# A change to a kernel

A Trainium2 kernel in Tile. Each change is traced through the code before it is run; then its result is given, and at the end why.

## The inputs

From the reference program:

~~~python
D_MODEL = 1024
BATCH = 1
SEQ = 256
DEPTH = 2
GRID_W = 64
CTX_LEN = 256
D_CONV = 512
CONV_K = 31
D_SSD = 512
SSD_HEADDIM = 64
SSD_HEADS = D_SSD // SSD_HEADDIM
SSD_GROUPS = 2
SSD_STATE = 128
SSD_CONV_K = 5
SSD_CHUNK = 128
D_BC = SSD_GROUPS * SSD_STATE
D_XBC = D_SSD + 2 * D_BC
D_MIX = D_CONV + D_SSD
D_IN = 2 * D_CONV + D_SSD + D_XBC + 2 * SSD_HEADS
MOE_GROUPS = 4
MOE_PER_GROUP = 4
N_EXPERTS = MOE_GROUPS * MOE_PER_GROUP
MOE_TOPK = 2
EXPERT_FF = 256
RMS_EPS = 1e-6
LN_EPS = 1e-5
DEPTH_2 = 4
CHUNK = 64
N_MIXERS = 3
EPS = 1e-6
N_FOX = (DEPTH_2 + 2) // 3
N_S5 = (DEPTH_2 + 1) // 3
N_POOL = DEPTH_2 // 3
FOX_HEADS = 16
FOX_HEAD_DIM = D_MODEL // FOX_HEADS
Q_BLOCK = 128
FOX_IN = 3 * D_MODEL + FOX_HEADS
FORGET_BIAS_CENTER = 3.0
S5_GROUP = 16
S5_GROUPS = D_MODEL // S5_GROUP
S5_STATE = 64
S5_DT_MIN = 1e-3
S5_DT_MAX = 1e-1
POOL_WINDOWS = (2, 4, 8, 16)
POOL_GROUPS = len(POOL_WINDOWS)
POOL_WIDTH = D_MODEL // POOL_GROUPS
F32 = jnp.float32
def setup_inputs(seed=0):
    out = dict(first_inputs(seed))
    for name, value in second_inputs(seed + 1).items():
        if name != "x":
            out[name + "_2"] = value
    return out
def setup_inputs(seed=0):
    import zlib
    import numpy as np
    out = dict(_drawn_inputs(seed))
    spreads = {}
    factors = {'g_mix': 3.019,
     'conv_ln_g': 5.606,
     'conv_ln_b': 5.427,
     'ssd_conv_b': 7.797,
     'd_skip': 64.0,
     'ssd_norm_g': 8.363,
     'b_router_group': 39.857,
     'b_router_expert': 27.828,
     's5_a_re_2': 64.0,
     's5_b_re_2': 2.92,
     's5_b_im_2': 2.849,
     's5_c_re_2': 2.9,
     's5_c_im_2': 2.858,
     'pool_b_2': 8.0,
     'g_ffn': 4.906,
     'conv_b': 2.727}
    for name, (base, spread) in spreads.items():
        noise = np.random.default_rng([zlib.crc32(name.encode()), seed]).standard_normal(out[name].shape)
        drawn = base * np.exp(spread * noise) if base else spread * noise
        out[name] = jnp.asarray(drawn.astype(out[name].dtype))
    for name, factor in factors.items():
        out[name] = (out[name] * factor).astype(out[name].dtype)
    return out
~~~

## The kernel

This version passes the check below. Parts that the changes do not touch are left out, as marked.

~~~python
from contextlib import ExitStack
import concourse.bass as bass
import concourse.tile as tile
from concourse import mybir
from concourse._compat import with_exitstack
F32 = mybir.dt.float32
F32R = mybir.dt.float32r
I32 = mybir.dt.int32
BF16 = mybir.dt.bfloat16
AF = mybir.ActivationFunctionType
ALU = mybir.AluOpType
AX = mybir.AxisListType
PSUM = bass.MemoryType.PSUM
P = 128
D = 1024
KC = D // P
T = 256
# ... lines 18 to 22 left out
N_EXP = 16
class Net:
    def __init__(self, ctx, tc, inp, out):
# ... lines 26 to 28 left out
        self.dp = ctx.enter_context(tc.tile_pool(name="scratch", bufs=1, space=bass.MemoryType.DRAM))
# ... lines 30 to 32 left out
    def mm3(self, out, wh, wl, xh, xl, start, stop):
        self.mm(out, wh, xh, start, False)
        self.mm(out, wh, xl, False, False)
        self.mm(out, wl, xh, False, stop)
    def split(self, hi, lo, src, lo_eng=None):
        self.nc.scalar.activation(hi, src, AF.Copy)
        (lo_eng or self.nc.vector).tensor_tensor(lo, src, hi.bitcast(F32), op=ALU.subtract)
    def wpool(self, c, raw, w):
        self.wp = c.enter_context(self.tc.tile_pool(name="weights", bufs=1))
        self.wbufs = raw, w
    def raw(self, src, a, n):
        r = self.wp.tile([P, a, n], F32, name="raw", tag="raw", bufs=self.wbufs[0])
        self.nc.sync.dma_start(r, src)
        return r
    def piece(self, src, shape, lo_eng=None, pool=None):
        p, n = pool or (self.wp, self.wbufs[1])
        wh = p.tile([P] + shape, F32R, name="wh", tag="wh", bufs=n)
        wl = p.tile([P] + shape, F32R, name="wl", tag="wl", bufs=n)
        self.split(wh, wl, src, lo_eng)
        return wh, wl
# ... lines 53 to 92 left out
    def rstd(self, r, ps, n, eps=0):
        self.nc.scalar.activation(r, ps, AF.Sqrt, bias=self.eps[:, eps:eps + 1], scale=1.0 / n)
# ... lines 95 to 113 left out
                    self.tmp = c2.enter_context(tc.tile_pool(name="tmp", bufs=1))
# ... lines 115 to 158 left out
    def ada(self, l):
# ... lines 160 to 162 left out
        raw = [None]
        def prep(u):
            g, half, q = u // 4, u // 2 % 2, u % 2
            if q == 0:
                raw[0] = self.raw(w[:, 4 * half:4 * half + 4, 512 * g:512 * g + 512], 4, 512)
            r = raw[0][:, 2 * q:2 * q + 2]
            return r if l else self.piece(r, [2, 512], nc.gpsimd if u >= 16 or u % 3 == 1 else None)
        def turn(b, a0, a1):
            pv = self.PV[l]
            pt = self.pm.tile([P, 4, P], F32, name="adat", tag=self.mmtag)
            for j in range(4):
                nc.tensor.transpose(pt[:, j], rows[:, j], self.ident)
            pt = pt.rearrange("p j (a r) -> p a j r", r=32)
            o = AD[:, 16 * b:16 * b + 16].rearrange("p (a j) s -> p a j s", j=4)
            for a in range(a0, a1):
                nc.vector.tensor_tensor(o[:, a], pt[:, a, :, 0:2], pv["b_ada"][:, 16 * b + 4 * a:16 * b + 4 * a + 4, None].to_broadcast([P, 4, 2]), op=ALU.add)
            if l == 0:
                nc.vector.tensor_tensor(o, o, pt[:, :, :, 2:4], op=ALU.add)
            if b != 1 and a0 == 0:
                n, at, gn = (0, 8, "g_mix") if b == 0 else (1, 32, "g_ffn")
                nc.vector.scalar_tensor_tensor(A[:, n], AD[:, at:at + 8], 1.0, pv[gn][:, :, None].to_broadcast([P, 8, 2]),
                                               op0=ALU.add, op1=ALU.mult)
        ready = ps = None
        for u in range(48):
            cur = ready or prep(u)
# ... lines 188 to 191 left out
            for kk in range(2):
                k = 2 * (u % 4) + kk
                if l:
                    self.mm(ps[0:2], self.sc2[:, k], cur[:, kk], k == 0, k == 7)
                else:
                    self.mm(ps, self.sc4[:, k], cur[0][:, kk], k == 0, False)
                    self.mm(ps, self.sc4[:, k], cur[1][:, kk], False, k == 7)
            if u % 4 == 3:
                a, n = u // 4 % 4, 2 if l else 4
                nc.scalar.activation(rows[32 * a:32 * a + n], ps[0:n].rearrange("p (j n) -> p j n", j=4), AF.Copy)
            if u == 39 and l:
                self.turns.append((turn, 2, 0, 2))
            elif u % 16 == 15:
                self.turns.append((turn, u // 16, 2 if u == 47 and l else 0, 4))
# ... lines 206 to 210 left out
    def fill(self, n, hold=False):
        for m in range(n):
            self.hold = hold and m == n - 1
            for g in self.adag:
                if next(g, self) is not self:
# ... lines 216 to 227 left out
    def ssq_end(self):
        r = self.rs1 = self.rsn[:, :self.ssn * T]
        self.nc.scalar.activation(r, self.ssq, AF.Sqrt, bias=self.eps[:, 0:1], scale=1.0 / D)
        self.nc.vector.reciprocal(r, r)
    def modulated(self, l, which, streams, out_f=None, each=None, xs=None):
# ... lines 233 to 236 left out
        for k in range(KC):
            t = self.tmp.tile([P, n], F32, name="nrm", tag="t2", bufs=self.t2b)
            f = self.tmp.tile([P, n], F32, name="nrmf", tag="t2", bufs=self.t2b) if out_f is None else out_f[:, k, :n]
            for s in range(streams):
                sl = slice(s * T, s * T + T)
                shift, scale = self.vec(l, 3 * which, k, s), self.A[l][:, which, k, s:s + 1]
                (nc.gpsimd if s else nc.vector).tensor_tensor(t[:, sl], self.hs[s][:, k], r[:, sl], op=ALU.mult)
                if s:
                    nc.scalar.activation(f[:, sl], t[:, sl], AF.Identity, bias=shift, scale=scale)
                else:
                    nc.vector.tensor_scalar(f[:, sl], t[:, sl], scale, shift, op0=ALU.mult, op1=ALU.add)
# ... lines 248 to 253 left out
    def mixer(self, l):
        nc, i = self.nc, self.i
        last = l == 1
        NS = 1 if last else 2
        NX = T * NS
        win = i["w_in"][l].rearrange("(k p) n -> p k n", p=P)
        wdr = self.raw(i[f"vec{l}"][:, VEC:VEC + KC * 16].rearrange("p (k n) -> p k n", k=KC), KC, 16)
        wd = self.wp.tile([P, KC, 32], F32R, name="wd32", tag="wh", bufs=self.wbufs[1])
        self.split(wd[:, :, 0:16], wd[:, :, 16:32], wdr)
        rug = [self.raw(win[:, :, at:at + 256], KC, 256) for at in (0, 512)]
        w0 = [self.piece(r[:, :, 0:P], [KC, P]) for r in rug]
        p0 = [self.pm.tile([P, NX], F32, name="proj", tag="mm") for _ in range(2)]
        pt = self.pm.tile([32, 4 * P], F32, name="tmw", tag="mm")
        def first(k, xh, xl):
            self.mm(pt, wd[:, k], xh[:, k], k == 0, False)
            self.mm(pt, wd[:, k], xl[:, k], False, k == KC - 1)
            for q in range(2):
                self.mm3(p0[q], w0[q][0][:, k], w0[q][1][:, k], xh[:, k, :NX], xl[:, k, :NX], k == 0, k == KC - 1)
# ... lines 272 to 276 left out
        bc = lambda t: t[:, None, :].to_broadcast([P, 4, 16])
# ... lines 278 to 280 left out
        nc.vector.tensor_tensor(dt, pd[:, :, 0:16], bc(pv["dtb"]), op=ALU.add)
        nc.vector.tensor_tensor(dt, dt, pd[:, :, 16:32], op=ALU.add)
        self.softplus(dt, dt, [4, 16])
        nc.vector.tensor_tensor(dta, dt, bc(a), op=ALU.mult)
        l0 = [True] + 35 * [False]
        def proj(wh, wl, n):
            ps = self.pm.tile([P, n], F32, name="proj", tag="mm")
            for k in range(KC):
                if k in (2, 6) and not last:
                    self.fill(1, l0.pop())
                self.mm3(ps, wh[:, k], wl[:, k], xh[:, k, :n], xl[:, k, :n], k == 0, k == KC - 1)
# ... lines 292 to 294 left out
        def conv(n):
            while n and convs:
                if next(convs[0], self) is self:
# ... lines 298 to 302 left out
        for c in range(4):
            b = c % 2
            if c == 2:
                rug = [self.raw(win[:, :, at:at + 256], KC, 256) for at in (256, 768)]
            pu, pg = p0 if c == 0 else [proj(*self.piece(r[:, :, b * P:b * P + P], [KC, P], nc.gpsimd if False else None), NX) for q, r in enumerate(rug)]
# ... lines 308 to 312 left out
        for a in range(4):
            r = self.raw(win[:, :, 1536 + 256 * a:1792 + 256 * a], KC, 256)
            for b in range(2):
                c = 2 * a + b
                ns = 1 if last and c >= 6 else 2
                ps = proj(*self.piece(r[:, :, b * P:b * P + P], [KC, P], nc.gpsimd if last else None), ns * T)
# ... lines 319 to 322 left out
        for a in range(2):
            r = self.raw(win[:, :, 1024 + 256 * a:1280 + 256 * a], KC, 256)
            for b in range(2):
                ps = proj(*self.piece(r[:, :, b * P:b * P + P], [KC, P], nc.gpsimd if last else None), NX)
# ... lines 327 to 344 left out
        ws, ps = {}, {}
        def wout(m, k0, k1):
            if k0 == 0:
                if m % 2 == 0:
                    ws["raw"] = self.raw(wo[:, :, P * m:P * m + 256], KC, 256)
                ws[m] = self.piece(ws["raw"][:, :, m % 2 * P:m % 2 * P + P], [KC, P])
                ps[m] = self.pm.tile([P, NX], F32, name="wout", tag="mm")
            for k in range(k0, k1):
                self.mm3(ps[m], ws[m][0][:, k], ws[m][1][:, k], mh[:, k, :NX], ml[:, k, :NX], k == 0, k == KC - 1)
# ... lines 354 to 380 left out
    def softplus(self, out, x, shape, pool=None):
# ... lines 382 to 385 left out
        nc.scalar.activation(e, e, AF.Exp, scale=-1.0)
# ... lines 387 to 443 left out
    def conv5(self, l, c, ps, xbc, ns):
# ... lines 445 to 448 left out
        nc.scalar.activation(xr[:, :, 2:T + 2], ps.rearrange("p (s t) -> p s t", s=ns), AF.Copy)
# ... lines 450 to 455 left out
    def conv_norm(self, l, cz, NX):
# ... lines 457 to 462 left out
        nc.scalar.activation(mu, pm, AF.Copy, scale=1.0 / 512)
# ... lines 464 to 466 left out
        ps = self.pm.tile([P, NX], F32, name="ssq", tag="mm")
# ... lines 468 to 475 left out
        self.rstd(r, ps, 512, eps=1)
# ... lines 477 to 480 left out
        for c in range(4):
            nc.scalar.activation(cz[:, c, :NX], cz[:, c, :NX], AF.Silu, bias=pv["ln_b"][:, c:c + 1], scale=pv["ln_g"][:, c:c + 1])
    def decays(self, dta, NS):
        nc, tmp, pm = self.nc, self.tmp, self.pm
        def parts(t, src):
            nc.gpsimd.memset(t.bitcast(F32), 0.0)
            nc.scalar.activation(t[0:16], src, AF.Copy)
# ... lines 488 to 509 left out
        for q in range(2):
            nc.scalar.activation(cols[:, q], pc[:, q], AF.Copy, scale=1.0 if q else -1.0)
# ... lines 512 to 520 left out
    def ssd(self, l, xbc, xdt, cz, dt, dta, rows, NS, ssq, conv, cnorm):
        nc, pv, tmp, pm = self.nc, self.PV[l], self.tmp, self.pm
# ... lines 523 to 530 left out
        def states():
            pw = pm.tile([P, 2, 16], F32, name="pw", tag="mm")
            self.mm(pw[:, 0, 0:8], self.GT, dta[:, 2, 0:8], True, False)
            self.mm(pw[:, 0, 0:8], self.ones, dta[:, 3, 0:8], False, False)
            self.mm(pw[:, 1, 0:8], self.GT, dta[:, 3, 0:8], False, False)
            self.mm(pw[:, 0, 8:16], self.LT, dta[:, 2, 8:16], False, False)
            self.mm(pw[:, 1, 8:16], self.LT, dta[:, 3, 8:16], False, False)
            self.mm(pw[:, 1, 8:16], self.ones, dta[:, 2, 8:16], False, True)
            wst = tmp.tile([P, 2, 16], F32, name="wst")
            nc.scalar.activation(wst, pw, AF.Exp)
            nc.vector.tensor_tensor(wst, wst, dt[:, 2:4], op=ALU.mult)
            yield
            for j in (2, 3):
                pt = pm.tile([P, 512], F32, name="ptx", tag="mm")
                js = slice(j * P, j * P + P)
                for c in range(4):
                    nc.tensor.transpose(pt[:, c * P:c * P + P], xbc[:, c, js], self.ident)
                for d in range(2):
                    nc.vector.tensor_tensor(hd(xw[:, j - 2, d]), hd(pt), wst[:, j - 2, 8 * d:8 * d + 8, None].to_broadcast([P, 8, 64]), op=ALU.mult)
                pb = pm.tile([P, 2, P], F32, name="ptb", tag="mm")
                for g in range(2):
                    nc.tensor.transpose(pb[:, g], xbc[:, 4 + g, js], self.ident)
                nc.scalar.activation(bt[:, j - 2], pb, AF.Copy)
                yield
            for d in range(2):
                ph = pm.tile([P, 512], F32, name="ph", tag="mm")
                for g in range(2):
                    gs = slice(g * T, g * T + T)
                    for j in range(2):
                        self.mm(ph[:, gs], bt[:, j, g], xw[:, j, d, gs], j == 0 and g == 0, j == 1)
                nc.scalar.activation(h0[:, d], ph, AF.Copy)
                yield
# ... lines 563 to 572 left out
        def carry(c):
# ... lines 574 to 576 left out
            for e in range(2):
# ... lines 578 to 582 left out
                nc.scalar.activation(eA[hs], pA[hs], AF.Copy)
# ... lines 584 to 611 left out
                pys[s, c] = pm.tile([P, T], F32, name="py", tag="mm")
# ... lines 613 to 623 left out
        live, n, before = [], 0, states()
# ... lines 625 to 627 left out
        while todo or live or later:
            if todo:
                live.insert(0, head(n, *todo.pop(0)))
            live = [g for g in live if next(g, self) is not self]
            while sums:
                sums.pop(0)()
            if next(before, self) is self and later:
# ... lines 635 to 653 left out
    def moe_dram(self, c, NT):
        dr = self.dr = c.enter_context(self.tc.tile_pool(name="edram", bufs=1, space=bass.MemoryType.DRAM))
        self.yd = dr.tile([2 * NT, D], F32, name="yd")
        self.ods = dr.tile([NT, N_EXP], I32, name="od"), dr.tile([NT, N_EXP], F32, name="wd")
        return dr
    def zero_rows(self):
# ... lines 660 to 662 left out
        for a in range(8):
            self.nc.gpsimd.dma_start(y[a], z[:, None, :].to_broadcast([P, D // T, T]))
# ... lines 665 to 668 left out
    def moe0(self, cap):
        nc, tc = self.nc, self.tc
        NS, NT, TC = 2, 2 * T, 4
        with ExitStack() as c2:
            self.t2b = 3
            tmp = self.tmp = c2.enter_context(tc.tile_pool(name="etmp", bufs=1))
            td = self.dr.tile([NT, D], F32, name="td")
            pe = self.pm = c2.enter_context(tc.tile_pool(name="pe", bufs=1, space=PSUM))
            self.mmtag, self.pxb = "py", 2
            ws = self.moe_weights(0)
# ... lines 679 to 682 left out
            early = [self.raw(w[0], KC, 256) for w in ws[:2]]
# ... lines 684 to 690 left out
            xy = self.b16("xy", F32, [P, 4, D])
# ... lines 692 to 699 left out
            def weighted(e):
                wcol = self.slot[3][2][:cap, e % 4:e % 4 + 1]
                def put(py):
                    py = py.rearrange("p a b -> p (a b)")
                    if e % 2 == 0:
                        hl[e // 2] = self.b16("yhl", F32R, [P, 2, 2, D])
                    y = hl[e // 2][:, e % 2]
                    nc.scalar.activation(y[:cap, 0], py[:cap], AF.Copy, scale=wcol)
                    nc.vector.scalar_tensor_tensor(y[:cap, 1], py[:cap], wcol, y[:cap, 0].bitcast(F32), op0=ALU.mult, op1=ALU.subtract)
                return put
            def residual(m, s, ps, last=False):
# ... lines 711 to 713 left out
                else:
                    t = tmp.tile([P, T], F32, name="res", tag="t2", bufs=self.t2b)
                    nc.scalar.activation(t, ps, AF.Copy, scale=self.vec(0, 5, m, s))
                    nc.gpsimd.tensor_tensor(o, o, t, op=ALU.add)
            def written(s):
                y = self.yd.rearrange("(j p k) d -> j p k d", p=P, k=2)
                for j in range(2):
                    nc.sync.dma_start(yt[:, j], y[2 * s + j])
                    for b in range(2):
                        bs = slice(512 * b, 512 * b + 512)
                        nc.gpsimd.tensor_tensor(yt[:, j, 0, bs], yt[:, j, 0, bs], yt[:, j, 1, bs], op=ALU.add)
            def added(e0):
                for m in range(KC):
# ... lines 727 to 730 left out
                    for j in range(2 if e0 == 12 else 0):
                        self.mm(px[:, T + j * P:T + j * P + P], yt[:, j, 0, m * P:m * P + P], self.ident, False, True)
# ... lines 733 to 735 left out
            pend = None
            for e in range(N_EXP + 1):
                if e < N_EXP:
                    if e == 0:
                        with tc.issue_after(self.placed.ins):
                            self.fill(1)
                        next(slots)
                    gather(e)
                    if e == 0:
                        with tc.issue_after(self.slotted.ins):
                            self.fill(1, True)
                        next(slots)
                        over = self.overflow(cap, TC, r, tmp, pe)
                        yt = self.b16("yt", F32, [P, 2, 2, D])
                    if e % 4 == 1:
                        next(slots, None)
                    gh, gl = self.gathered(xy[:, e % 2], gt[:, e % 2], cap, pe)
                    _, sidx, wcol, _, _ = self.slot[e // 4]
                    q = slice(e % 4, e % 4 + 1)
                    put = self.scattered(xy[:, 2 + e % 2], cap, wcol[:, q], sidx[:, q], NT) if e < 12 else weighted(e)
                    cur = self.expert(gh, gl, cap, [w[e] for w in ws], tmp, pe, put, early=None if e else early, spare=yt if 0 < e < 12 and e % 2 == 0 else None)
                if e == 0:
                    next(cur)
                    self.overflowed(over, TC, NT, xh, xl, ws, tmp, pe, lambda j: xy[:, 2 + j % 2],
                                    (yt[:, 0].rearrange("p k d -> p (k d)"), *(gt[:, 1, q].rearrange("p k n -> p (k n)") for q in range(2))))
                pend = self.expert_step(cur if e < N_EXP else None, pend, e == 0)
                if e == 10:
                    self.one_hots(cap, NT, tmp)
                if e == 13:
                    written(0)
                if e == 14:
                    for m in range(KC):
                        px = pe.tile([P, T], F32, name="px", tag="px", bufs=2)
                        for j in range(2):
                            nc.tensor.transpose(px[:, j * P:j * P + P], yt[:, j, 0, m * P:m * P + P], self.ident)
                        residual(m, 0, px)
                    written(1)
                if e == 16:
                    for _ in added(12):
                        pass
            self.ssq, self.ssn = pe.tile([P, NT], F32, name="ssq", tag="gu", bufs=2), NS
# ... lines 777 to 793 left out
    def expert_step(self, cur, pend, begun):
        for g in (cur, pend, cur, pend)[begun:]:
            if g is not None:
                next(g, None)
        return cur
    def overflowed(self, over, TC, NT, xh, xl, ws, tmp, pe, y, raw):
        nc, tc = self.nc, self.tc
        od, wd = self.ods
        with tc.If(over > 0):
            with tc.For_i(0, N_EXP, 1) as e:
# ... lines 804 to 807 left out
                one = [a[bass.ds(e, 1)].rearrange("a p k f -> p (a k) f") for a in ws]
                for j in range(TC):
                    js = slice(j * P, j * P + P)
                    for _ in self.expert(xh[:, :, js], xl[:, :, js], P, one, tmp, pe,
                                         self.scattered(y(j), P, wc[:, j:j + 1], oc[:, j:j + 1], NT), raw):
                        pass
    def moe1(self, cap):
        nc, tc = self.nc, self.tc
        NT, TC, G = T, 2, 4
        with ExitStack() as c2, ExitStack() as c3:
# ... lines 818 to 831 left out
            ws = self.moe_weights(1)
            y0 = tmp.tile([P, D], F32, name="y", tag="y", bufs=2)
# ... lines 834 to 859 left out
            def turned(e):
# ... lines 861 to 865 left out
                nc.scalar.activation(o[:cap], pt[:cap], AF.Copy)
# ... lines 867 to 872 left out
            rare = tmp.tile([P, 2 * D], F32, name="raw0"), tmp.tile([P, D], F32R, name="wh0"), tmp.tile([P, D], F32R, name="wl0")
            acc, ohts = [], []
            def added(e):
                wcol = self.slot[3][2][:cap, e % 4:e % 4 + 1]
                def put(py):
                    py = py.rearrange("p a b -> p (a b)")
                    y = self.b8("yhl").rearrange("p k t -> p (k t)").rearrange("p (a d) -> p a d", a=2)
                    nc.scalar.activation(y[:cap, 0], py[:cap], AF.Copy, scale=wcol)
                    nc.vector.scalar_tensor_tensor(y[:cap, 1], py[:cap], wcol, y[:cap, 0].bitcast(F32), op0=ALU.mult, op1=ALU.subtract)
                    def part(m):
                        for q in range(2):
                            self.mm(acc[m], y[:cap, q, m * P:m * P + P], ohts[e % 4][:cap], e == 12 and q == 0 and m % 2 == 0, e == 15 and q == 1)
                    if e < 15:
                        for m in range(KC):
                            part(m)
                    else:
                        self.tail(acc, part, tmp, pe)
                return put
            pend = None
            for e in range(N_EXP + 1):
                if e < N_EXP:
                    g, n = divmod(e, G)
# ... lines 895 to 897 left out
                    if e < 12:
                        _, sidx, wcol, _, _ = self.slot[g]
                        q = slice(n, n + 1)
                        put = self.scattered(tmp.tile([P, D], F32, name="y", tag="y", bufs=2), cap, wcol[:, q], sidx[:, q], NT)
                    else:
                        put = added(e)
                    es = slice(n * cap, n * cap + cap)
                    cur = self.expert(gts[g][:, 0, :, es], gts[g][:, 1, :, es], cap, [w[e] for w in ws], tmp, pe, put)
                if e == 0:
                    next(cur)
                    self.overflowed(over, TC, NT, xh, xl, ws, tmp, pe, lambda j: tmp.tile([P, D], F32, name="y", tag="y", bufs=2), rare)
# ... lines 909 to 913 left out
                pend = self.expert_step(cur if e < N_EXP else None, pend, e == 0)
# ... lines 915 to 920 left out
                if e == 13:
                    y = self.yd.rearrange("(j p k) d -> j p k d", p=P, k=2)
                    yt = []
                    for j in range(TC):
                        yt.append(self.b8("yt", F32).rearrange("p k t -> p (k t)").rearrange("p (k d) -> p k d", k=2))
                        nc.scalar.dma_start(yt[j], y[j])
                        for b in range(2):
                            bs = slice(512 * b, 512 * b + 512)
                            nc.gpsimd.tensor_tensor(yt[j][:, 0, bs], yt[j][:, 0, bs], yt[j][:, 1, bs], op=ALU.add)
                if e == 14:
                    for j in range(TC):
                        for m in range(KC):
                            self.mm(acc[m][:, j * P:j * P + P], yt[j][:, 0, m * P:m * P + P], self.ident, False, False)
    def tail(self, acc, part, tmp, pe):
# ... lines 935 to 938 left out
        for m in range(KC):
            part(m)
# ... lines 941 to 943 left out
            nc.scalar.activation(self.gh[:, m], x, AF.Copy, scale=g)
            nc.vector.scalar_tensor_tensor(self.gl[:, m], x, g, self.gh[:, m].bitcast(F32), op0=ALU.mult, op1=ALU.subtract)
# ... lines 946 to 948 left out
            nc.scalar.activation(s2, x, AF.Square, scale=V["g1"][:, m:m + 1])
            self.mm(ssq[:, 0], self.ones, s1, m == 0, False)
            self.mm(ssq[:, 1], self.ones, s2, False, m == KC - 1)
        nc.scalar.activation(self.rs1, ssq[:, 0], AF.Identity, bias=self.eps[:, 0:1], scale=1.0 / D)
        r = self.rs = self.rsn[:, T:]
        nc.scalar.activation(r, self.rs1, AF.Copy, scale=EPS)
        nc.vector.scalar_tensor_tensor(r, ssq[:, 1], 1.0 / D, r, op0=ALU.mult, op1=ALU.add)
# ... lines 956 to 958 left out
    def scattered(self, y, n, wcol, sidx, NT):
        nc = self.nc
        def put(py):
            nc.scalar.activation(y[:n], py[:n].rearrange("p a b -> p (a b)"), AF.Copy, scale=wcol[:n])
            nc.gpsimd.indirect_dma_start(out=self.yd, out_offset=bass.IndirectOffsetOnAxis(ap=sidx[:n], axis=0), in_=y[:n], in_offset=None,
                                         bounds_check=2 * NT - 1, oob_is_err=False)
        return put
    def gathered(self, t, o, cap, pe):
        nc = self.nc
        gh, gl = o[:, 0], o[:, 1]
        for b in range(2):
# ... lines 970 to 974 left out
            self.split(gh[:, s, :cap], gl[:, s, :cap], px[:, :, :cap])
        return [gh[:, :, :cap], gl[:, :, :cap]]
    def expert(self, xh, xl, n, ws, tmp, pe, put, rare=None, early=None, spare=None):
        nc = self.nc
        def raw(w, a, b):
            if rare is None:
                return self.raw(w, a, b)
            r = rare[0].rearrange("p (a b) -> p a b", a=a)
            nc.sync.dma_start(r, w)
            return r
        def piece(src, shape):
            if rare is None:
                return self.piece(src, shape)
            h, l = (r.rearrange("p (a b) -> p a b", b=shape[-1]) if len(shape) > 1 else r for r in rare[1:])
            self.split(h, l, src)
            return h, l
        bank = dict(tag="px", bufs=self.pxb) if rare else {}
        gu = pe.tile([P, 2, 256], F32, name="gu", **(bank or dict(tag="gu", bufs=2)))
        rs, ready = early or [None, None], {}
        part = lambda q, b: piece(rs[q][:, 4 * b:4 * b + 4], [4, 256])
        for q in range(2):
            if spare is not None:
                rs[q] = spare[:, q].rearrange("p a (b n) -> p (a b) n", n=256)
                nc.sync.dma_start(rs[q], ws[q])
            rs[q] = rs[q] or raw(ws[q], KC, 256)
            for b in range(2):
                wh, wl = ready.pop((q, b), None) or part(q, b)
                for kk in range(4):
                    k = 4 * b + kk
                    self.mm(gu[:n, q], xh[:, k], wh[:, kk], k == 0 and q == 0, False)
                    self.mm(gu[:n, q], xh[:, k], wl[:, kk], False, False)
                    self.mm(gu[:n, q], xl[:, k], wh[:, kk], False, k == KC - 1)
            if q == 0:
                if early:
                    ready = {(1, b): part(1, b) for b in range(2)}
                yield
        hid = tmp.tile([P, 256], F32, name="hid", tag="hid" if rare is None else "t2", bufs=2 if rare is None else self.t2b)
# ... lines 1012 to 1014 left out
        ph = pe.tile([P, 2, P], F32, name="ph", **(bank or dict(tag="ph", bufs=1)))
# ... lines 1016 to 1021 left out
        rd = raw(ws[2], 2, D)
        py = pe.tile([P, 2, 512], F32, name="py", bufs=1)
        for f in range(2):
            wh, wl = piece(rd[:, f], [D])
            for q in range(2):
                qs = slice(512 * q, 512 * q + 512)
                self.mm(py[:n, q], hh[:, f, :n], wh[:, qs], f == 0, False)
                self.mm(py[:n, q], hh[:, f, :n], wl[:, qs], False, False)
                self.mm(py[:n, q], hl[:, f, :n], wh[:, qs], False, f == 1)
        put(py)
# ... lines 1032 to 1045 left out
    def router_weights(self, l):
        nc, i = self.nc, self.i
        wr = self.raw(i[f"vec{l}"][:, VEC + KC * 16:].rearrange("p (k n) -> p k n", k=KC), KC, 20)
# ... lines 1049 to 1051 left out
    def routed(self, l, NS, f, rows, tmp, pr, nf, xs):
        nc = self.nc
        TC, NT = 2 * NS, NS * T
# ... lines 1055 to 1074 left out
    def route(self, TC, lg, tmp, pr):
# ... lines 1076 to 1080 left out
        tt = lambda o, a, b, op: nc.vector.tensor_tensor(o, a, b, op=op)
# ... lines 1082 to 1084 left out
        rest = t16("p2")
        nc.vector.scalar_tensor_tensor(rest, o1, -1e30, e, op0=ALU.mult, op1=ALU.add)
        _, o2 = self.first_max(rest, "u", tmp, [TC, 4, 4])
# ... lines 1088 to 1119 left out
    def slots(self, cap, TC, r, tmp, pr):
# ... lines 1121 to 1137 left out
        for g in range(4):
# ... lines 1139 to 1144 left out
            if TC == 2:
                nc.scalar.activation(oh, ohr, AF.Copy)
# ... lines 1147 to 1167 left out
            if g == 0:
                yield
                weights()
                rest = tmp.tile([P, TC, N_EXP], F32, name="rest", tag="t2", bufs=self.t2b)
                nc.vector.tensor_copy(c[:, :, :, 4], comb)
                nc.vector.tensor_tensor(rest, comb, c[:, :, :, 4], op=ALU.subtract)
                nc.vector.tensor_copy(c[:, :, :, 5], rest)
                nc.vector.tensor_tensor(rest, rest, c[:, :, :, 5], op=ALU.subtract)
                nc.vector.tensor_copy(c[:, :, :, 6], rest)
# ... lines 1177 to 1187 left out
        nc.vector.tensor_scalar(o, place, float(cap), None, op0=ALU.is_gt)
# ... lines 1189 to 1229 left out
    def bank(self, shape, dt=F32):
        return self.pm.tile(shape, dt, name="mm", tag="mm", bufs=8)
    def acc(self):
        b = [self.bank([P, 2, T]) for _ in range(KC // 2)]
# ... lines 1234 to 1249 left out
    def rstd2(self, ps):
        r = self.tmp.tile([P, T], F32, name="rstd", tag="rstd", bufs=2)
        self.nc.scalar.activation(r, ps, AF.Sqrt, bias=self.eps[:, 0:1], scale=1.0 / D)
        self.nc.vector.reciprocal(r, r)
        return r
    def prep_begin(self, g):
        self.g = g
        if g is not None:
            self.gh, self.gl = self.b8("gh"), self.b8("gl")
    def prep(self, k):
        nc = self.nc
        x = self.x[:, k]
        if self.g is not None:
            s = self.g[:, k:k + 1]
            nc.scalar.activation(self.gh[:, k], x, AF.Copy, scale=s)
            nc.vector.scalar_tensor_tensor(self.gl[:, k], x, s, self.gh[:, k].bitcast(F32), op0=ALU.mult, op1=ALU.subtract)
# ... lines 1266 to 1273 left out
    def prep_end(self):
        self.rs = None
    def norm(self):
        if self.rs is None:
            ps = self.bank([P, T])
            for q in range(2):
                self.mm(ps, self.ones, self.sq[q], q == 0, q == 1)
            self.rs = self.rstd2(ps)
        return self.rs
    def ffn(self, l, gnext, lag=3, each=None, aside=None):
# ... lines 1284 to 1287 left out
        gh, gl = self.gh, self.gl
        acc = self.acc()
        with self.tc.tile_pool(name="ffn", bufs=1) as fp:
            left = self.ffn_body(fp, w, wd, n, acc, gh, gl, lag, aside)
# ... lines 1292 to 1305 left out
    def ffn_body(self, fp, w, wd, n, acc, gh, gl, lag, aside):
        nc = self.nc
        downs = []
        for c in range(n // 2):
            r = [self.raw(w[:, :, q * n * P + 256 * c:q * n * P + 256 * c + 256], KC, 256) for q in range(2)]
            rd = self.raw(wd[:, 2 * c:2 * c + 2], 2, D)
            for s in range(2):
                f = 2 * c + s
                gu = self.bank([P, 2, T])
                for q in range(2):
                    wh, wl = self.piece(r[q][:, :, s * P:s * P + P], [KC, P])
                    for k in range(KC):
                        self.mm3(gu[:, q], wh[:, k], wl[:, k], gh[:, k], gl[:, k], k == 0 and q == 0, k == KC - 1)
                        if k == 3:
                            rs = self.norm()
                t = fp.tile([P, 2, T], F32, name="ft", tag="ft", bufs=2)
                nc.vector.tensor_tensor(t, gu, rs[:, None, :].to_broadcast([P, 2, T]), op=ALU.mult)
                nc.scalar.activation(t[:, 0], t[:, 0], AF.Silu)
                a = fp.tile([P, T], F32, name="fa", tag="fa", bufs=1)
                nc.vector.tensor_tensor(a, t[:, 0], t[:, 1], op=ALU.mult)
                ah = fp.tile([P, T], F32R, name="fh", tag="fh", bufs=lag)
                al = fp.tile([P, T], F32R, name="fl", tag="fl", bufs=lag)
                self.split(ah, al, a)
                if downs and f <= n - lag:
                    q = downs.pop(0)
                    for m in range(KC):
                        self.ffn_down(acc, m, *q)
                downs.append((f, n - 1, *self.piece(rd[:, s], [D], pool=(fp, lag)), ah, al))
                if aside:
                    aside()
        return downs
# ... lines 1337 to 1343 stand in the diff
            m, q = divmod(c, nw)
            if c not in open_:
                if m % 2 == 0:
                    raws[q] = self.raw(ws[q][:, :, m * P:m * P + 256], KC, 256)
                open_[c] = [*self.piece(raws[q][:, :, m % 2 * P:m % 2 * P + P], [KC, P]), self.bank([P, T])]
            wh, wl, ps = open_[c]
# ... lines 1350 to 1360 stand in the diff
            for c in range(nw * m, nw * m + nw):
                part(c, 7 if c < 3 else 0, KC)
            emit(m, [open_.pop(nw * m + q)[2] for q in range(nw)])
    def fox(self, j, gnext, aside=None):
        with self.tc.tile_pool(name="fox", bufs=1) as fp:
            oh, ol, rest = self.fox_body(j, fp, aside or (lambda: None))
            self.prep_begin(gnext)
            def emit(m, ps):
                self.nc.vector.tensor_tensor(self.x[:, m], self.x[:, m], ps[0], op=ALU.add)
                self.prep(m)
            self.linear([self.i["fox_w_out_2"][j].rearrange("(k p) n -> p k n", p=P)], oh, ol, emit, rest)
            self.prep_end()
    def fox_body(self, j, fp, aside):
        nc, i = self.nc, self.i
        w = i["fox_w_in_2"][j].rearrange("(k p) n -> p k n", p=P)
        gh, gl = self.gh, self.gl
        t = lambda n, shape, bufs=2, dt=F32: fp.tile(shape, dt, name=n, tag="fox_" + n, bufs=bufs)
        wfh, wfl = self.piece(self.raw(i["fox_f"][:, j].rearrange("p (k n) -> p k n", k=KC), KC, 16), [KC, 16])
        pf = self.bank([16, T])
        for k in range(KC):
            self.mm3(pf, wfh[:, k], wfl[:, k], gh[:, k], gl[:, k], k == 0, k == KC - 1)
        rs = self.norm()
        f = t("f", [16, T], 1)
        nc.vector.tensor_tensor(f, pf, rs[0:16], op=ALU.mult)
# ... lines 1385 to 1393 left out
        v = t("v", [P, 2, D], 1)
        for b in range(4):
            r = self.raw(w[:, :, 2 * D + 256 * b:2 * D + 256 * b + 256], KC, 256)
            pv = self.bank([P, 2, 256])
            for h in range(2):
                wh, wl = self.piece(r[:, 4 * h:4 * h + 4], [4, 256])
                aside()
                for kk in range(4):
                    k = 4 * h + kk
                    for q in range(2):
                        qs = slice(q * P, q * P + P)
                        self.mm(pv[:, q], gh[:, k, qs], wh[:, kk], k == 0 and q == 0, False)
                        self.mm(pv[:, q], gh[:, k, qs], wl[:, kk], False, False)
                        self.mm(pv[:, q], gl[:, k, qs], wh[:, kk], False, k == KC - 1)
            if b == 0:
                rcol = t("rcol", [P, 2], 1)
                pr = self.bank([P, 2, P])
                for q in range(2):
                    nc.tensor.transpose(pr[:, q], rs[:, q * P:q * P + P], self.ident)
                nc.vector.tensor_copy(rcol, pr[:, :, 0])
            for q in range(2):
                nc.scalar.activation(v[:, q, 256 * b:256 * b + 256], pv[:, q], AF.Copy, scale=rcol[:, q:q + 1])
        oh, ol = self.b8("oh"), self.b8("ol")
        pend = iter(())
        for a in range(4):
            rq = self.raw(w[:, :, 256 * a:256 * a + 256], KC, 256)
            rk = self.raw(w[:, :, D + 256 * a:D + 256 * a + 256], KC, 256)
            for b in range(2):
                qk = t("qk", [P, 2, T])
                for q, (raw, sc) in enumerate(((rq, 0.125), (rk, 1.0))):
                    wh, wl = self.piece(raw[:, :, b * P:b * P + P], [KC, P])
                    aside()
                    ps = self.bank([P, T])
                    for k in range(KC):
                        self.mm3(ps, wh[:, k], wl[:, k], gh[:, k], gl[:, k], k == 0, k == KC - 1)
                    nc.vector.scalar_tensor_tensor(qk[:, q], ps, sc, rs, op0=ALU.mult, op1=ALU.mult)
# ... lines 1430 to 1435 left out
    def heads(self, c, qk, v, c48, oh, ol, t):
        nc = self.nc
        ps = []
        for e in range(2):
            h = 2 * c + e
            es = slice(64 * e, 64 * e + 64)
            L = self.bank([P, 3, P])
# ... lines 1443 to 1460 left out
        for e in range(2):
            pT = self.bank([P, 3, P])
# ... lines 1463 to 1468 left out
        po = self.bank([P, T])
# ... lines 1470 to 1503 left out
    def pool_layer(self, ffn, g, gnext):
        with self.tc.tile_pool(name="cnt", bufs=1) as ct:
            steps = self.bands(ct)
            xh, xl = (ct.tile([P, 2, D], F32R, name=n) for n in ("pxh", "pxl"))
            def each(m):
                px = self.bank([P, 2, P])
# ... lines 1510 to 1515 left out
            with self.tc.tile_pool(name="pool", bufs=1) as fp:
                self.pool_body(g, gnext, fp, xh, xl)
    def pool_body(self, g, gnext, fp, xh, xl):
# ... lines 1519 to 1521 left out
        ps = self.bank([P, 2])
# ... lines 1523 to 1526 left out
        self.rstd(r, ps, D)
        bh, bl = (t(n, [P, 2, 4, T], 1, F32R) for n in ("bh", "bl"))
        for j in range(2):
            ts = slice(0, P + 16) if j == 0 else slice(P, T)
            rest = slice(P + 16, T) if j == 0 else slice(0, P)
            for b in (bh, bl):
                nc.gpsimd.memset(b[:, j, :, rest].bitcast(F32), 0.0)
            o = self.band[:, j, :, ts]
            nc.scalar.activation(bh[:, j, :, ts], o, AF.Copy, scale=r[:, j:j + 1])
            nc.vector.scalar_tensor_tensor(bl[:, j, :, ts], o, r[:, j:j + 1], bh[:, j, :, ts].bitcast(F32), op0=ALU.mult, op1=ALU.subtract)
        self.prep_begin(gnext)
        def window(gi):
            dm = t("dm", [P, 2, T], 3)
            dh, dl = t("dh", [P, 2, T], 3, F32R), t("dl", [P, 2, T], 3, F32R)
            for q in range(2):
                k = 2 * gi + q
                ks = slice(k * P, k * P + P)
                ps = self.bank([P, T])
                for j in range(2):
                    self.mm3(ps, xh[:, j, ks], xl[:, j, ks], bh[:, j, gi], bl[:, j, gi], j == 0, j == 1)
                nc.vector.scalar_tensor_tensor(dm[:, q], ps, g[:, k:k + 1], self.ic[:, gi], op0=ALU.mult, op1=ALU.mult)
                self.split(dh[:, q], dl[:, q], dm[:, q])
            raw = self.raw(wp[gi].rearrange("(k p) n -> p k n", p=P), 2, 256)
            return dh, dl, *self.piece(raw, [2, 256])
        ahead = [window(0)]
        for gi in range(4):
            if gi + 1 < 4:
                ahead.append(window(gi + 1))
            dh, dl, wh, wl = ahead.pop(0)
            for q in range(2):
                m = 2 * gi + q
                ps = self.bank([P, T])
                for k in range(2):
                    ms = slice(q * P, q * P + P)
                    self.mm3(ps, wh[:, k, ms], wl[:, k, ms], dh[:, k], dl[:, k], k == 0, k == 1)
                nc.vector.scalar_tensor_tensor(x[:, m], ps, self.V["ps"][:, m:m + 1], x[:, m], op0=ALU.mult, op1=ALU.add)
                self.prep(m)
        self.prep_end()
    def s5_setup(self):
        nc, i = self.nc, self.i
        v = nc.vector
        NS = 32
# ... lines 1569 to 1582 left out
        zi, thl, k1 = tt(), tt(), tt()
# ... lines 1584 to 1591 left out
        yield from self.reduce(zi, k1)
# ... lines 1593 to 1603 left out
        for q in range(2):
# ... lines 1605 to 1607 left out
            bc = lambda t: t[:, :, None].to_broadcast([P, NS, 16])
            v.tensor_tensor(ang, bc(thh), nb, op=ALU.mult)
            yield
            yield from self.reduce(ang, kk)
            v.tensor_tensor(lo, bc(thl), nb, op=ALU.mult)
# ... lines 1613 to 1645 left out
        self.bcd = self.dp.tile([KC, P, 9, P], F32, name="bcd")
# ... lines 1647 to 1650 left out
        def store(t, q):
            self.tc.keep_in_program_order(nc.gpsimd.dma_start(self.bcd.rearrange("m p q n -> q p m n")[q], t))
        def turned(dst, pad, scale):
            for m in range(0, KC, 4):
                ps = self.bank([P, 4, P])
                for b in range(4):
                    nc.tensor.transpose(ps[:, b], pad[:, m + b], self.ident)
                nc.scalar.activation(dst[:, m:m + 4], ps, AF.Copy, scale=scale)
# ... lines 1659 to 1681 left out
        ps = self.bank([P, KC, 32])
# ... lines 1683 to 1689 left out
        for a in range(4):
            r = slice(32 * a, 32 * a + 32)
            nc.scalar.activation(cb[r, :, r], ps[r], AF.Copy)
# ... lines 1693 to 1715 left out
    def s5_table(self, sp, su):
        nc = self.nc
        NS = 32
# ... lines 1719 to 1722 left out
        tt = lambda *a, **k: keep(g.tensor_tensor(*a, **k))
# ... lines 1724 to 1759 left out
    def s5(self, st, gnext):
# ... lines 1761 to 1763 left out
        yh, yl = self.b8("yh"), self.b8("yl")
        ys, us, bcs = {}, {}, {}
        live = []
        halves = lambda a: a.rearrange("p (k j) -> p j k", j=2)
        def state(m, a):
            s = 4 * m + a
            r = slice(32 * a, 32 * a + 32)
            tab, bc, u = self.tab[:, s], bcs[m], us[m]
            bu = self.bank([P, 2, P])
            for q in range(2):
                for j in range(2):
                    self.mm(bu[:, q], bc[r, 2 * j + q], u[r, j], q == 0 and j == 0, q == 1 and j == 1)
            A, B, Z = t("A", [P, 2, P], 3), t("B", [P, 2, P], 3), t("Z", [P, 2, P], 2)
            nc.vector.tensor_tensor(A, bu, tab, op=ALU.mult)
            nc.vector.tensor_tensor(B[:, 0], bu[:, 0], tab[:, 1], op=ALU.mult)
            nc.vector.tensor_tensor(B[:, 1], bu[:, 1], tab[:, 0], op=ALU.mult)
            nc.gpsimd.tensor_tensor(Z[:, 0], A[:, 0], A[:, 1], op=ALU.add)
            nc.gpsimd.tensor_tensor(Z[:, 1], B[:, 1], B[:, 0], op=ALU.subtract)
            yield
            rr = self.s5r[:, s:s + 1].to_broadcast([P, P])
            for q in range(2):
                nc.vector.tensor_tensor_scan(Z[:, q], rr, Z[:, q], 0.0, ALU.mult, ALU.add)
            A, B = t("A", [P, 2, P], 3), t("B", [P, 2, P], 3)
            nc.vector.tensor_tensor(A, Z, tab, op=ALU.mult)
            nc.gpsimd.tensor_tensor(B[:, 0], Z[:, 0], tab[:, 1], op=ALU.mult)
            nc.gpsimd.tensor_tensor(B[:, 1], Z[:, 1], tab[:, 0], op=ALU.mult)
            yield
            if a == 0:
                ys[m] = self.bank([P, 2, P])
            y = ys[m]
            self.mm(y[r, 0], bc[:, 8, r], u[:, 0], True, False)
            for n, (q, v) in enumerate(((0, A[:, 0]), (2, A[:, 1]), (1, B[:, 0]), (1, B[:, 1]))):
                odd, even = ((4, 6), (5, 7), (9, 10))[q]
                self.mm(y[r, 1], bc[:, odd, r], v, False, n == 3)
                self.mm(y[r, 0, 1:], bc[:, even, r], v[:, 0:P - 1], False, n == 3)
            if a == 3:
                yy = t("yy", [P, T])
                nc.vector.scalar_tensor_tensor(halves(yy), u, self.V["d"][:, m:m + 1], y, op0=ALU.mult, op1=ALU.add)
                nc.scalar.activation(yy, yy, AF.Gelu_apprx_tanh)
# ... lines 1803 to 1835 stand in the diff
            g = t("g", [P, T])
            nc.scalar.activation(g, ps[1], AF.Sigmoid)
            nc.vector.tensor_tensor(g, ps[0], g, op=ALU.mult)
# ... lines 1839 to 1845 stand in the diff
        out = []
        def each(m):
            y = self.tmp.tile([P, T], F32, name="finy", tag="rstd", bufs=2)
            nc.scalar.activation(y, self.x[:, m], AF.Copy, scale=self.V["final"][:, m:m + 1])
            if m % 4 == 0:
                out.append([self.bank([P, 4, P]) for _ in range(2)])
            for j in range(2):
                nc.tensor.transpose(out[m // 4][j][:, m % 4], y[:, j * P:j * P + P], self.ident)
        self.ffn(3, None, each=each)
        ps = self.bank([P, 2])
        for j in range(2):
            for q in range(2):
                self.mm(ps[:, j:j + 1], self.sq[q][:, j * P:j * P + P], self.ones[:, 0:1], j == 0 and q == 0, j == 1 and q == 1)
        r = self.tmp.tile([P, 2], F32, name="rcol")
        self.rstd(r, ps, D)
        o = self.b8("fin", F32).rearrange("p k t -> p (k t)").rearrange("p (j h n) -> p j h n", j=2, h=2)
        dst = self.out.rearrange("a (j p) (h n) -> j p (a h) n", p=P, h=2)
        for j in range(2):
            for h in range(2):
                ps = out[h][j].rearrange("p a b -> p (a b)")
                if h:
                    nc.scalar.activation(o[:, j, h], ps, AF.Copy, scale=r[:, j:j + 1])
# ... lines 1868 to 1875 left out
def layout(inputs):
# ... lines 1877 to 1899 left out
    new["fox_f"] = np.stack([chunks(m[:, 3 * D:]) for m in a["fox_w_in_2"]], axis=1)
# ... lines 1901 to 1912 left out
def kernel(**inputs):
# ... lines 1914 to 1920 left out
    out = nc.dram_tensor("out", (1, T, D), F32, kind="ExternalOutput").ap()
# ... lines 1922 to 1925 left out
~~~

## The check

Each version is built for the chip and then run in the instruction-level simulator with its race detector on. The run must end, and the outputs must be finite and agree with the reference within bounds. A version can fail by a data race, a semaphore race, a deadlock, NaN or inf, wrong values, a read of memory that it has not written, or a refusal by the build. The simulator fills memory that was never written with NaN and refuses most reads of bytes that still belong to an earlier tile. Tile gives a tile its slot at its first write; tiles of one tag take their slots in the order in which the code first writes them, while other ready work may be reordered; a deadlock over slots is found when the kernel is built.

## Change 1, to the kernel above

~~~diff
--- before.py
+++ after.py
@@ -1337,7 +1337,7 @@
     def ffn_down(self, acc, m, f, last, dh, dl, ah, al):
         ms = slice(m * P, m * P + P)
         self.mm3(acc[m], dh[:, ms], dl[:, ms], ah, al, f == 0 and m % 2 == 0, f == last)
-    def linear(self, ws, src_h, src_l, emit, rest):
+    def linear(self, ws, src_h, src_l, emit, rest, plan=((0, 0, 7), (1, 0, 7), None, (2, 0, 3), None, (2, 3, 7))):
         nw = len(ws)
         raws, open_ = [None] * nw, {}
         def part(c, k0, k1):
@@ -1350,11 +1350,11 @@
             for k in range(k0, k1):
                 self.mm3(ps, wh[:, k], wl[:, k], src_h[:, k], src_l[:, k], k == 0, k == KC - 1)
         rest = iter(rest)
-        for c, k0, k1 in ((0, 0, 7), (1, 0, 7), (None, 0, 0), (2, 0, 3), (None, 0, 0), (2, 3, 7)):
-            if c is None:
+        for p in plan:
+            if p is None:
                 next(rest, None)
             else:
-                part(c, k0, k1)
+                part(*p)
         for _ in rest:
             pass
         for m in range(ws[0].shape[2] // P):
@@ -1803,33 +1803,28 @@
                 self.split(yh[:, m], yl[:, m], yy)
         def turn(*new):
             live[:] = [g for g in [*new, *live] if next(g, self) is not self]
-        raw = [None]
-        def part(m):
+        raw = None
+        for m in range(KC):
             if m % 2 == 0:
-                raw[0] = self.raw(w[:, :, P * m:P * m + 256], KC, 256)
-            return self.piece(raw[0][:, :, m % 2 * P:m % 2 * P + P], [KC, P])
-        ahead = part(0)
-        for m in range(KC + 1):
-            if m < KC:
-                wh, wl = ahead
-                ahead = part(m + 1) if m + 1 < KC else None
-                us[m] = t("u", [P, 2, P], 3)
-                bcs[m] = t("bc", [P, 11, P], 2)
-                nc.sync.dma_start(bcs[m][:, 0:9], self.bcd[m])
-                for q in range(2):
-                    nc.scalar.activation(bcs[m][:, 9 + q], bcs[m][:, 4 + 2 * q], AF.Copy, scale=-1.0)
-                ps = self.bank([P, T])
+                raw = self.raw(w[:, :, P * m:P * m + 256], KC, 256)
+            wh, wl = self.piece(raw[:, :, m % 2 * P:m % 2 * P + P], [KC, P])
+            us[m] = t("u", [P, 2, P], 4)
+            bcs[m] = t("bc", [P, 11, P], 3)
+            nc.sync.dma_start(bcs[m][:, 0:9], self.bcd[m])
+            for q in range(2):
+                nc.scalar.activation(bcs[m][:, 9 + q], bcs[m][:, 4 + 2 * q], AF.Copy, scale=-1.0)
+            ps = self.bank([P, T])
             for a in range(4):
-                if m < KC:
-                    for k in (2 * a, 2 * a + 1):
-                        self.mm3(ps, wh[:, k], wl[:, k], self.gh[:, k], self.gl[:, k], k == 0, k == KC - 1)
-                    rs = self.norm()
-                if m:
-                    turn(state(m - 1, a))
-            if m < KC:
-                nc.vector.tensor_tensor(us[m], halves(ps), halves(rs), op=ALU.mult)
+                for k in (2 * a, 2 * a + 1):
+                    self.mm3(ps, wh[:, k], wl[:, k], self.gh[:, k], self.gl[:, k], k == 0, k == KC - 1)
+                rs = self.norm()
+                if 4 * m + a >= 8:
+                    turn(state(*divmod(4 * m + a - 8, 4)))
+            nc.vector.tensor_tensor(us[m], halves(ps), halves(rs), op=ALU.mult)
         wg = i["s5_w_glu_2"][0].rearrange("(k p) n -> p k n", p=P)
-        def drain():
+        def states():
+            for s in range(4 * KC - 8, 4 * KC):
+                yield turn(state(*divmod(s, 4)))
             while live:
                 yield turn()
         def emit(m, ps):
@@ -1839,7 +1834,7 @@
             nc.vector.tensor_tensor(self.x[:, m], self.x[:, m], g, op=ALU.add)
             self.prep(m)
         self.prep_begin(gnext)
-        self.linear([wg[:, :, q * D:q * D + D] for q in range(2)], yh, yl, emit, drain())
+        self.linear([wg[:, :, q * D:q * D + D] for q in range(2)], yh, yl, emit, states(), (None, (0, 0, 3), None, (0, 3, 6), None, (0, 6, 7), (1, 0, 4), None, (1, 4, 7), None, (2, 0, 4), None, (2, 4, 7)))
         self.prep_end()
     def last(self):
         nc = self.nc
~~~

### Trace

1. The diff, hunk by hunk.
 - `linear` gains a `plan` argument whose default is the old sequence; `None` replaces `(None, 0, 0)`, and `part(*p)` replaces `part(c, k0, k1)`.
 - `s5` main loop: the look-ahead weight piece is dropped. `u` goes from 3 to 4 buffers and `bc` from 2 to 3. The loop runs `range(KC)` instead of `range(KC + 1)`, and states start 8 quarter-steps late (`4 * m + a - 8`) instead of 4.
 - `drain` becomes `states`, which starts states 24 to 31 and then drains `live`.
 - The `linear` call in `s5` passes its own plan. It touches `yh`, `yl`, and the banks of tag "mm".

2. Default plan. `fox` calls `linear` without a plan. The default tuples are (0,0,7), (1,0,7), None, (2,0,3), None, (2,3,7), which are the old ones in the old order. `next(rest, None)` is called at the same two places, so `fox` is unchanged.

3. Turn arithmetic. `turn(*new)` builds `[*new, *live]` and advances each once. `state` has two `yield` lines, so a state takes three advances: `bu` to Z, the scan to B, then the `y` matmuls and, for `a == 3`, the Gelu and `self.split(yh[:, m], yl[:, m], yy)`. State s begun in turn s therefore finishes in turn s+2. Row m of `yh` is written in turn 4m+3+2 = 4m+5: row 0 in turn 5, row 4 in turn 21, row 5 in turn 25, row 6 in turn 29, row 7 in turn 33.

4. Main loop trips. At m=0 and m=1, `4 * m + a` is 0 to 7 and no state starts. At m=2, a=0 the value 8 starts state (0,0), which reads `us[0]` and `bcs[0]`, both written in trip 0. In a middle trip, m=4, a=1, state 9 = (2,1) starts and reads `us[2]`, written at the end of trip 2. In the last trip, m=7, a=3, value 31 starts state 23 = (5,3). After the loop, turn 23 is done: states up to 21 are finished, while 22 and 23 are live. Rows 0 to 4 of `yh` are written; rows 5, 6 and 7 are not.

5. Do the buffer counts hold? `us[m]` is written at quarter-step 4m+3. With 4 slots it replaces `us[m-4]`, whose last read is turn 4(m-4)+5 = 4m-11, traced at quarter-step 4m-3, which is earlier. `bcs[m]` with 3 slots replaces `bcs[m-3]`, last read in turn 4m-7, traced at quarter-step 4m+1. That is slightly after the request for `bcs[m]`.
 Can that wait close a cycle? The pending work is the third step of state (m-3,3). It needs `bcs[m-3]`, `us[m-3]` and its own A and B tiles, none of which comes from `bcs[m]`. The projection matmuls between them need `wh`, `wl`, `gh`, `gl` and a bank, not `bcs[m]`. Ready work may pass the waiting DMA, so the slot is freed. The older code had the same overlap: `bcs[m-2]` was last read in turn 4m-3, traced in trip m at a=1. No cycle shows here.

6. Space. `u` grows by 2·128·4 = 1,024 bytes per partition and `bc` by 11·128·4 = 5,632 bytes, 6,656 in all. The pool definition of `t` and the other live pools are in left-out lines, so the total cannot be formed.

7. Banks. `open_` holds chunks 0, 1 and 2 through the states, while `bu` tiles and a `ys` tile pass through tag "mm" with `bufs=8`. Would a long-held bank block later requests? In `ffn`, `acc()` holds four banks while `gu` takes one for every f, so a long-held bank does not stop the free ones from being reused. Here three open banks, one or two `ys` and up to three `bu` fit in eight.

8. The new plan against step 3. `states()` runs one turn per `next(rest, None)`, starting with turn 24, since `range(4 * KC - 8, 4 * KC)` is 24 to 31. `part` reads `src_h[:, k]` for `k in range(k0, k1)`.
 - None: turn 24; `(0, 0, 3)` reads rows 0, 1, 2, all written.
 - None: turn 25, state 23 finishes and row 5 is written; `(0, 3, 6)` reads rows 3, 4, 5, all written.
 - None: turn 26, state 24 finishes; `(0, 6, 7)` reads row 6.
 
 Who writes row 6 before that? Only state (6,3) = 27, which has not even begun at turn 26 and finishes in turn 29.

9. Could the row index be misread? `divmod(27, 4)` is (6, 3), and only `a == 3` reaches the split. `range(6, 7)` contains 6. In the older code, the loop reached m = KC, so turn 31 was done before `linear`, and row 6 (turn 29) existed when `(0, 0, 7)` read it. The new delay moved row 6 behind four further turns, and the plan supplies three before its first use.

10. The remaining plan entries. `(1, 0, 4)` reads rows 0 to 3 safely. None: turn 27; `(1, 4, 7)` reads rows 4, 5 and again the unwritten 6. None: turn 28; `(2, 0, 4)` is fine. None: turn 29, row 6 is written; `(2, 4, 7)` is fine. `for _ in rest` finishes row 7 before `part(c, 7, KC)`. Two entries are thus too early.

11. What does the early read meet? `yh` and `yl` come from `self.b8("yh")` and `self.b8("yl")` and are new tiles. Their first writes are row 0, so each has its slot, but nothing has put data in row 6 under this name. Tile tracks dependencies in the order in which the code issues instructions: a read traced before its write gets no edge from that write; the write instead waits for the read. So no schedule places the split of row 6 ahead of the matmul of chunk 0 at k=6. The matmul reads bytes that are either unwritten or an earlier `b8` tile's.

12. Weighing. The riskiest slot and bank changes close in steps 5 and 7. The early read of `yh[:, 6]` and `yl[:, 6]` by `(0, 6, 7)` happens on every schedule. It would otherwise produce NaN or wrong sums, but the simulator meets the read itself first. A space refusal remains possible but is not shown by any printed line. The forecast is a failure by a read of memory not yet written by its tile.

Verdict before the run: it reads memory that it has not written, or goes out of bounds (chance of passing: 4 in 100).

### Result

The version read memory that it had not written, or went out of bounds.

~~~text
RuntimeError: Attempt to read data for sbuf tensor yh_14420 (id: 1872) accessed memory that's potentially conflicting with
  - gl_11627 (line 1236, id: 1508)
~~~

## Trying a fix

Steps 8, 10 and 11 found it: `(0, 6, 7)` and `(1, 4, 7)` read row 6 before turn 29 writes it. `yh_14420` (id 1872) is the tile read; `gl_11627` (line 1236, id 1508) is the earlier tile still owning the bytes. Both row-6 reads must follow the sixth `None`.

~~~diff
--- before.py
+++ after.py
@@ -1835,5 +1835,5 @@
             self.prep(m)
         self.prep_begin(gnext)
-        self.linear([wg[:, :, q * D:q * D + D] for q in range(2)], yh, yl, emit, states(), (None, (0, 0, 3), None, (0, 3, 6), None, (0, 6, 7), (1, 0, 4), None, (1, 4, 7), None, (2, 0, 4), None, (2, 4, 7)))
+        self.linear([wg[:, :, q * D:q * D + D] for q in range(2)], yh, yl, emit, states(), (None, (0, 0, 3), None, (0, 3, 6), None, (1, 0, 4), None, (1, 4, 6), None, (2, 0, 4), None, (2, 4, 7), (0, 6, 7), (1, 6, 7)))
         self.prep_end()
     def last(self):
~~~

Six `None` entries run turns 24 to 29, so row 5 exists before `(0, 3, 6)` and row 6 before all three of its reads. Chunks 0, 1 and 2 still cover k 0 to 6 once each, in order, and open in the same order. No tile or byte is added. The remaining risk is a later fault hidden by this one, perhaps in banks or weight slots; three open chunks were already held before, so it weighs little. Chance of passing: 90 in 100.

The patched version passed the check.

The run confirms that the patched order passes, with the build accepting its slots and space; it was not run on a chip. The patch cures the fault: row 6's split is now traced before all its reads. It gives up having chunk 0's and chunk 1's row-6 matmuls between turns 26 and 28. Two more `None` entries before `(1, 4, 7)`, with `(0, 6, 7)` moved behind them, would be another place to mend.

## Why change 1 failed

Tile makes dependencies from access order, so a row must be traced as written before it is traced as read. That rule decides the case. In the kernel above, the trip m = KC ran every turn up to 31 before `linear`, which protected row 6.

On a chip (not run) the matmul would take stale `gl` data, since the later write is ordered after the read, so the sums would be wrong: harm, by the code.

The trace in hindsight. Steps 8 and 10 decided it by comparing the turns run with the turn that writes each row. Step 9 is false in "moved row 6 behind four further turns": the loop stops after turn 23, so six turns, 24 to 29, are needed, against the three supplied. Step 6 left the space total open because the pools are in left-out lines; the failing run met the read, so the build had accepted the space and slots. Step 5 is false where it gives the pending work as the third step of state (m-3,3) alone: when `bcs[m]` is requested, turns up to 4m-9 are done, so the third step of state (m-3,2), in turn 4m-8, has still to read `bcs[m-3]` too. It needs nothing from `bcs[m]` either, so the conclusion stands. The patched version keeps the same buffer counts and passes, so the conclusions of steps 5 and 7 are borne out by the build.

To carry over. When a change delays producers and interleaves their remaining steps with a consumer's plan, number the turns, compute the turn that writes each row, and compare it with the turns run before each plan entry that reads that row.
